# A change to a kernel

A Trainium2 kernel in raw Bass. Each change is traced through the code before it is run; then its result is given, and at the end why.

## The inputs

From the reference program:

~~~python
D_MODEL = 1024
BATCH = 1
SEQ = 512
DEPTH = 2
N_MIXERS = 2
N_SUBLAYERS = 3
ATTN_HEADS = 8
ATTN_HEAD_DIM = D_MODEL // (2 * ATTN_HEADS)
ATTN_V_DIM = 2 * ATTN_HEAD_DIM
Q_BLOCK = 128
NUM_BUCKETS = 32
MAX_DISTANCE = 128
HGRN_EXPAND = 128
HGRN_HEADS = D_MODEL // HGRN_EXPAND
HGRN_FORGET_DIM = HGRN_HEADS * HGRN_EXPAND
HGRN_HEAD_V = D_MODEL // HGRN_HEADS
HGRN_CHUNK = 64
D_FF = 2816
N_ATTN_LAYERS = (DEPTH + 1) // 2
N_HGRN_LAYERS = DEPTH // 2
EPS = 1e-6
DEPTH_2 = 1
GLA_HEADS = 4
GLA_DK = 48
GLA_DV = 96
GLA_GATE_RANK = 16
GLA_GATE_NORM = 16.0
GLA_CHUNK = 64
DSA_HEADS = 6
DSA_DH = 64
IDX_HEADS = 4
IDX_DIM = 32
TOPK_MAX = 256
QUERY_BLOCK = 128
POOL_GROUPS = 4
POOL_GC = 64
POOL_WINDOWS = (2, 4, 8, 16)
REL_BUCKETS = 32
REL_MAX_DIST = 128
GLA_W = GLA_HEADS * GLA_DV
DSA_W = DSA_HEADS * DSA_DH
POOL_W = POOL_GROUPS * POOL_GC
D_MIX = GLA_W + DSA_W + POOL_W
IN_COLS = sum(IN_SIZES)
_drawn_inputs = setup_inputs
def setup_inputs(seed=0):
    out = dict(first_inputs(seed))
    for name, value in second_inputs(seed + 1).items():
        if name != "x":
            out[name + "_2"] = value
    return out
def setup_inputs(seed=0):
    import zlib
    import numpy as np
    out = dict(_drawn_inputs(seed))
    spreads = {}
    factors = {'norm_g': 4.046,
     'attn_q_gain': 8.0,
     'attn_k_gain': 8.0,
     'attn_subln_gain': 8.0,
     'hgrn_out_gain': 25.08,
     'gla_gate_b_2': 18.137,
     'gla_norm_g_2': 22.685,
     'rel_bias_2': 64.0,
     'pool_scale_2': 18.654,
     'norm_g_2': 3.616,
     'gla_gate_w2_2': 3.954}
    for name, (base, spread) in spreads.items():
        noise = np.random.default_rng([zlib.crc32(name.encode()), seed]).standard_normal(out[name].shape)
        drawn = base * np.exp(spread * noise) if base else spread * noise
        out[name] = jnp.asarray(drawn.astype(out[name].dtype))
    for name, factor in factors.items():
        out[name] = (out[name] * factor).astype(out[name].dtype)
    return out
~~~

## The kernel

This version passes the check below. Parts that the changes do not touch are left out, as marked.

~~~python
from contextlib import ExitStack
import concourse.bass as bass
from concourse import mybir
P = 128
T = 512
D = 1024
KD = D // P
TT = T // P
FF = 2816
KF = FF // P
KH = KF // 2
SLOT = KH * P
EPS = 1e-6
HEADS = 8
HD = 64
LEVELS = 7
GH, GK, GV = 4, 48, 96
DH = 6
IH = 4
TOPK = 128
LAMBDA_INIT = 0.2
NEG = -1.0e30
LOW = -3.0e38
ALU = mybir.AluOpType
ACT = mybir.ActivationFunctionType
F32 = mybir.dt.float32
F32R = mybir.dt.float32r
AX_X = mybir.AxisListType.X
SIZES = (("gq", 192), ("gk", 192), ("gv", 384), ("gz", 16), ("ggate", 384), ("dq", 384), ("dk", 384),
# ... lines 30 to 51 left out
SECOND = second_blocks()
NATURAL = ("gv", "dv")
UP, DOWN = 2 * KF, 2 * KD
FIRST = {}
# ... lines 56 to 60 left out
BLOCKS = _at
def tiles_of(n):
    for f in ("F0", "F1", "F2", "F3"):
        if FIRST[f] + UP <= n < FIRST[f] + UP + DOWN:
            return KH
    return 9 if n >= FIRST["OUT"] else KD
class Line:
    def __init__(self, eng, own):
        self.eng, self.own, self.count, self.last, self.i, self.per = eng, own, {}, None, None, {}
    def __call__(self, ins, sem=None):
        sem = sem or self.own
        ins.then_inc(sem, 1)
        self.count[sem.name] = self.count.get(sem.name, 0) + 1
        self.last = sem
        return ins
    def value(self, sem):
        n = self.count.get(sem.name, 0)
        per = self.per.get(sem.name, 0)
        return self.i * per + n if self.i is not None and per else n
    def settle(self):
        if self.last is not None:
            self.eng.wait_ge(self.last, self.value(self.last))
# ... lines 83 to 96 left out
def program(nc, x, c, ada_w, ada_b, norm_g, ffn_w_in, ffn_w_down, attn_w_qkv, attn_w_o, attn_q_gain,
# ... lines 98 to 101 left out
    with ctx:
        def sb(name, shape, dt=F32, where=ctx):
            return where.enter_context(nc.sbuf_tensor(name, shape, dt))
        def sem(name):
            return ctx.enter_context(nc.semaphore(name))
# ... lines 107 to 112 left out
        ada = sb("ada", [P, 4, D])
        ada_sum = sb("ada_sum", [P, D])
        ident = sb("ident", [P, P])
        ones = sb("ones", [P, P])
# ... lines 117 to 120 left out
        cact = sb("cact", [P, KD])
# ... lines 122 to 124 left out
        sumsq = sb("sumsq", [P, T])
# ... lines 126 to 128 left out
        tmp = sb("tmp", [P, 4, T])
# ... lines 130 to 161 left out
        masks = sb("masks", [P, 8, P], F32, ph)
        hE, hqE, hkE, hP = (ada[:, i, :].rearrange("p (a n) -> p a n", n=T) for i in range(4))
        heG, hqG = tmp[:, 2, :], tmp[:, 3, :]
        hkd = sb("hkd", [P, T], F32, ph)
        hkn = sb("hkn", [P, T], F32, ph)
        hst = (rows[:, 0, :], rows[:, 1, :], hkn[:, 3 * P:4 * P])
        ho = ada_sum[:, 0:T]
        zero = ada_sum[:, T:2 * T]
        reset = ada_sum[:, 0:T]
        ph.close()
        ph = ExitStack()
# ... lines 173 to 181 left out
        s2 = sb("s2", [P, 3, 1, T], F32, ph)
        spare = ada[:, :, :].rearrange("p a (b n) -> p (a b) n", n=T)
        work, at2 = spare[:, 0:6, :], spare[:, 6:8, :]
        o2 = ada_sum[:, :].rearrange("p (a n) -> p a n", n=T)
        gE = s2[:, :, 0, :]
        poolw = sb("poolw", [P, 2, P], F32, ph)
# ... lines 188 to 194 left out
        B = [ctx.enter_context(nc.psum_tensor(f"bank{i}", [P, T], F32)) for i in range(8)]
        bias_dram = nc.dram_tensor("bias_scratch", (2, 8, P, 640), F32)
# ... lines 197 to 201 left out
        used = sem("used")
        ada_used = sem("ada_used")
        ada_done = sem("ada_done")
        setup = sem("setup")
        setup2 = sem("setup2")
# ... lines 207 to 212 left out
        sum_ready = sem("sum_ready")
        rms_ps = sem("rms_ps")
        rstd_ready = sem("rstd_ready")
        t_ready = sem("t_ready")
        hhi_ready = sem("hhi_ready")
# ... lines 218 to 295 left out
        def norm_col(i, j):
            return cols[:, 0, 8 * i + j:8 * i + j + 1]
        C_C, C_HG, C_LB, C_SUB, C_PS, C_QG, C_KG, C_GB, C_GN, C_AB = 64, 72, 80, 88, 89, 91, 92, 93, 95, 96
        L_EPS, L_ONE, L_NLAM, L_ZERO = 0, 1, 2, 3
# ... lines 300 to 313 left out
        def plus(i, per, base):
            return base if i is None else i * per + base
        HORDER = [("q", j) for j in range(8)] + [("v", j) for j in range(8)] + \
                 [("g", j) for j in range(8)] + [("f", j) for j in range(8)]
        HCOL = {"q": 0, "f": 1, "v": 2, "g": 3}
        FFN = (("F0", 0, 0, 3, 6), ("F1", 0, 1, 9, 9), ("F2", 1, 0, 0, 0), ("F3", 1, 1, 0, 0))
        def landings(n):
            total = 0
            for m in range(n % 4, n + 1, 4):
                if m >= FIRST["OUT"]:
                    total += 2
                elif m >= FIRST["P2"]:
                    total += len(SECOND[m - FIRST["P2"]][2])
                else:
                    total += 1
            return 16 * total
        def tmp_out(t):
            return tmp[:, 2 * (t % 2):2 * (t % 2) + 2, :]
        def load_ada(pool, q, kk, l, col, i=None):
            if q or kk >= 4:
                pool.wait_ge(ada_used, plus(i, 8, 8 * q + kk - 3))
            pool.dma_start(ada[:, kk % 4, :], ada_v[l, kk, :, col])\
                .then_inc((ada_landed if q < 3 else ada_landed_sw)[kk % 4], 16)
        def ada_loads(pool, q0, parts):
            with pool.Fori(0, parts) as i:
                for kk in range(8):
                    load_ada(pool, q0, kk, q0 // 9, bass.ds(plus(i, D, (q0 % 9) * D), D), i)
        def hgrn_pool(pool, line):
            g = nc.gpsimd
# ... lines 343 to 366 left out
        def level_at(n):
            return n // LEVELS * (LEVELS + 1) + n % LEVELS + 1
        def pv_h(h):
            return HEADS * TT + h
        def bias_tiles(act, dst, m, heads):
            src = bass.AP(tensor=bias_dram, offset=m * 8 * P * 640 + P - 1, ap=[[639, P], [P * 640, heads], [1, T]])
            act.dma_start(dst, src).then_inc(toep_in, 16)
        def split_hi(act, line, n, i=None):
            if n >= BLOCKS:
                return
            k = tiles_of(n)
            base = landings(n)
            act.wait_ge(landed[n % 4], plus(i, 16, base))
            if n >= 2:
                act.wait_ge(used, plus(i, 4, n - 1))
            if k == 9:
                line(nc.scalar.activation(w_hi[0:GV, n % 2, 0:GH * P], raw[0:GV, n % 4, 0:GH * P], ACT.Copy))
                line(nc.scalar.activation(w_hi[:, n % 2, GH * P:9 * P], raw[:, n % 4, GH * P:9 * P], ACT.Copy), hi_ready)
            else:
                line(nc.scalar.activation(w_hi[:, n % 2, 0:k * P], raw[:, n % 4, 0:k * P], ACT.Copy), hi_ready)
        def split_lo(dve, line, n, i=None):
            if n >= BLOCKS:
                return
            k = tiles_of(n)
            dve.wait_ge(hi_ready, plus(i, 4, n + 1))
            if k == 9:
                line(nc.vector.tensor_tensor(w_lo[0:GV, n % 2, 0:GH * P], raw[0:GV, n % 4, 0:GH * P],
                                             w_hi[0:GV, n % 2, 0:GH * P].bitcast(F32), ALU.subtract))
                line(nc.vector.tensor_tensor(w_lo[:, n % 2, GH * P:9 * P], raw[:, n % 4, GH * P:9 * P],
                                             w_hi[:, n % 2, GH * P:9 * P].bitcast(F32), ALU.subtract), lo_ready)
            else:
                line(nc.vector.tensor_tensor(w_lo[:, n % 2, 0:k * P], raw[:, n % 4, 0:k * P],
                                             w_hi[:, n % 2, 0:k * P].bitcast(F32), ALU.subtract), lo_ready)
        def residual_dve(dve, line, n, j, i=None):
            jj = plus(i, 2, j)
            dve.wait_ge(used, plus(i, 4, n + 1))
            bank = B[j % 2]
            xj = xT[:, bass.ds(jj, 1), :].rearrange("p a n -> p (a n)") if i is not None else xT[:, j, :]
            gc = gate_col[:, bass.ds(jj, 1)] if i is not None else gate_col[:, j:j + 1]
            line(nc.vector.scalar_tensor_tensor(out=xj, in0=bank[:, :], scalar=gc, in1=xj,
                                                op0=ALU.mult, op1=ALU.add), x_ready)
            dve.wait_ge(sq_ready, line.value(x_ready))
            line(nc.vector.tensor_tensor(sumsq[:, :], sumsq[:, :], sq[:, :], ALU.add), sum_ready)
        def residual_act(act, line, count, j, i=None):
            jj = plus(i, 2, j)
            act.wait_ge(x_ready, plus(i, 2, count))
            xj = xT[:, bass.ds(jj, 1), :].rearrange("p a n -> p (a n)") if i is not None else xT[:, j, :]
            line(nc.scalar.activation(sq[:, :], xj, ACT.Square), sq_ready)
        def product(pe, n, out_ap, xs, i=None, waits=None, rows_of=None):
# ... lines 416 to 428 left out
        H_TILES = [(h_hi[:, k, :], h_lo[:, k, :]) for k in range(KD)]
# ... lines 430 to 455 left out
        def norm_pe(pe, m):
            pe.wait_ge(sum_ready, KD * (m + 1))
            nc.tensor.matmul(B[5][:, :], ones[:, :], sumsq[:, :], start=True, stop=True).then_inc(rms_ps, 1)
        def norm_act(act, line, m, after):
            nc.scalar.preload_act_table_set("natural_log_exp_and_others")
            act.wait_ge(rms_ps, m + 1)
            line(nc.scalar.activation(lnt[:, :], B[5][:, :], ACT.Ln, bias=eps_c, scale=1.0 / D))
            line.settle()
            line(nc.scalar.activation(rstd[:, :], lnt[:, :], ACT.Exp, scale=-0.5), rstd_ready)
            if after:
                nc.scalar.preload_act_table(after)
            if m == 7:
                return
            for j in range(KD):
                act.wait_ge(t_ready, KD * m + j + 1)
                shift = mod[:, 24 * m + j:24 * m + j + 1] if m < 6 else small[:, 7:8]
                line(nc.scalar.activation(h_hi[:, j, :], tmp[:, j % 4, :], ACT.Identity, bias=shift), hhi_ready)
        def norm_dve(dve, line, m):
            if m < 6:
                line(nc.vector.tensor_scalar(scale_col[:, :], mod[:, 24 * m + 8:24 * m + 16], 1.0, None, ALU.add))
                line(nc.vector.tensor_scalar(gate_col[:, :], mod[:, 24 * m + 16:24 * m + 24],
                                             1.0 if m % 3 == 1 else 0.5, None, ALU.mult))
                line.settle()
                line(nc.vector.tensor_tensor(scale_col[:, :], scale_col[:, :], cols[:, 0, 8 * m:8 * m + 8], ALU.mult))
            else:
                line(nc.vector.tensor_copy(scale_col[:, :], cols[:, 0, 8 * m:8 * m + 8]))
                line(nc.vector.memset(gate_col[:, :], 1.0))
            dve.wait_ge(rstd_ready, m + 1)
            line(nc.vector.memset(sumsq[:, :], 0.0))
            line.settle()
            if m == 7:
                return
            def lower(j):
                dve.wait_ge(hhi_ready, KD * m + j + 1)
                shift = mod[:, 24 * m + j:24 * m + j + 1] if m < 6 else small[:, 7:8]
                line(nc.vector.scalar_tensor_tensor(out=h_lo[:, j, :], in0=tmp[:, j % 4, :], scalar=shift,
                                                    in1=h_hi[:, j, :].bitcast(F32), op0=ALU.add,
                                                    op1=ALU.subtract), h_ready)
            for j in range(KD):
                if j >= 4:
                    dve.wait_ge(h_ready, KD * m + j - 3)
                line(nc.vector.scalar_tensor_tensor(out=tmp[:, j % 4, :], in0=xT[:, j, :],
                                                    scalar=scale_col[:, j:j + 1], in1=rstd[:, :],
                                                    op0=ALU.mult, op1=ALU.mult), t_ready)
                if j:
                    lower(j - 1)
            lower(KD - 1)
        NORM_OF = {"F0": 0, "QKV": 1, "F1": 2, "F2": 3, "HIN": 4, "F3": 5, "P2": 6}
        RES_OF = {"F0": 1, "WO": 2, "F1": 3, "F2": 4, "HO": 5, "F3": 6, "OUT": 7}
        def ffn_pe(pe, name, fidx, q0, parts):
            n0 = FIRST[name]
            hb = KD * NORM_OF[name]
            def up(n, i, m, with_ada):
                for s in range(2):
                    pe.wait_ge(g_ready, plus(i, 2, 1 + KF * fidx + 2 * m + s))
                    for b in range(2):
                        product(pe, n + 2 * s + b, B[2 * s + b][:, :], H_TILES, i,
                                (h_ready, hb + 1) if s == b == 0 else None)
                if with_ada:
                    ada_pe(pe, q0 + m, i)
            if parts:
                with pe.Fori(0, parts) as i:
                    up(n0, i, 0, True)
            with pe.Fori(0, KF // 2 - parts) as i:
                up(n0 + 4 * parts, i, parts, False)
            pe.wait_ge(g_ready, 2 + KF * (fidx + 1))
            xb = KD * RES_OF[name]
            with pe.Fori(0, KD // 2) as i:
                for s in range(2):
                    pe.wait_ge(x_ready, plus(i, 2, xb + s - 1))
                    bank = B[s][:, :]
                    for b in range(2):
                        n = n0 + UP + 2 * s + b
                        pe.wait_ge(lo_ready, plus(i, 4, n + 1))
                        for k in range(KH):
                            f = b * KH + k
                            wh, wl = w_hi[:, n % 2, k * P:(k + 1) * P], w_lo[:, n % 2, k * P:(k + 1) * P]
                            nc.tensor.matmul(bank, wh, g_hi[:, f, :], start=(f == 0), stop=False)
                            nc.tensor.matmul(bank, wh, g_lo[:, f, :], start=False, stop=False)
                            last = nc.tensor.matmul(bank, wl, g_hi[:, f, :], start=False, stop=(f == KF - 1))
                        last.then_inc(used, 1)
        def ada_pe(pe, q, i=None):
            pe.wait_ge(ada_used, plus(i, 8, 8 * q + 8))
            for j in range(KD):
                col = B[4][:, bass.ds(plus(i, 8, 8 * q + j), 1)] if i is not None else B[4][:, 8 * q + j:8 * q + j + 1]
                last = nc.tensor.matmul(col, ada_sum[:, j * P:(j + 1) * P], ones[:, 0:1], start=True, stop=True)
            last.then_inc(ada_done, 1)
        def ada_dve(dve, line, q, kk, i=None):
            if q < 3:
                dve.wait_ge(ada_landed[kk % 4], 16 * (2 * q + kk // 4 + 1))
            else:
                dve.wait_ge(ada_landed_sw[kk % 4], plus(i, 32, 16 * (2 * (q - 3) + kk // 4 + 1)))
            if kk == 0:
                if q or i is not None:
                    dve.wait_ge(ada_done, plus(i, 1, q))
                line(nc.vector.tensor_scalar(ada_sum[:, :], ada[:, 0, :], cact[:, 0:1], None, ALU.mult), ada_used)
            else:
                dve.wait_ge(ada_used, plus(i, 8, 8 * q + kk))
                line(nc.vector.scalar_tensor_tensor(out=ada_sum[:, :], in0=ada[:, kk % 4, :],
                                                    scalar=cact[:, kk:kk + 1], in1=ada_sum[:, :],
                                                    op0=ALU.mult, op1=ALU.add), ada_used)
        def ada_take(dve, line, q0, parts):
            dve.wait_ge(ada_done, q0 + parts)
            a, b = 8 * q0, 8 * (q0 + parts)
            m = min(b, P)
            if a < m:
                line(nc.vector.tensor_tensor(mod[:, a:m], B[4][:, a:m], cols[:, 1, a:m], ALU.add))
            if b > P:
                line(nc.vector.tensor_tensor(mod[:, P:b], B[4][:, P:b], cols[:, 0, C_AB:C_AB + b - P], ALU.add))
            line.settle()
        def ffn_act(act, line, name, fidx, parts):
            n0 = FIRST[name]
            def up(n, i, m):
                for s in range(2):
                    split_hi(act, line, n + 2 * s + 1, i)
                    split_hi(act, line, n + 2 * s + 2, i)
                    f0 = KF * fidx + 2 * m + s
                    act.wait_ge(used, plus(i, 4, n + 2 * s + 2))
                    if f0:
                        act.wait_ge(gt_ready, plus(i, 2, f0))
                    line(nc.scalar.activation(sq[:, :], B[2 * s][:, :], ACT.Silu), silu_ready)
                    act.wait_ge(gt_ready, plus(i, 2, f0 + 1))
                    fi = g_hi[:, bass.ds(plus(i, 2, 2 * m + s), 1), :].rearrange("p a n -> p (a n)")
                    line(nc.scalar.activation(fi, tmp[:, s, :], ACT.Copy), ghi_ready)
            if n0 == 0:
                up(n0, None, 0)
            k = 1 if n0 == 0 else 0
            line.loop(k, KF // 2 - 1, lambda i: up(n0 + 4 * k, i, k), ((hi_ready, 4), (silu_ready, 2), (ghi_ready, 2)))
            up(n0 + 4 * (KF // 2 - 1), None, KF // 2 - 1)
            xb = KD * RES_OF[name]
            def down(n, i, m):
                for s in range(2):
                    split_hi(act, line, n + 2 * s + 1, i)
                    split_hi(act, line, n + 2 * s + 2, i)
                    residual_act(act, line, xb + 2 * m + s + 1, 2 * m + s, i)
            line.loop(0, KD // 2 - 1, lambda i: down(n0 + UP, i, 0), ((hi_ready, 4), (sq_ready, 2)))
            down(n0 + UP + 4 * (KD // 2 - 1), None, KD // 2 - 1)
        def ffn_dve(dve, line, name, fidx, q0, parts):
            n0 = FIRST[name]
            def up(n, i, m, with_ada):
                for s in range(2):
                    split_lo(dve, line, n + 2 * s + 1, i)
                    if with_ada:
                        for kk in ((0, 1, 2), (5, 6, 7))[s]:
                            ada_dve(dve, line, q0 + m, kk, i)
                    split_lo(dve, line, n + 2 * s + 2, i)
                    f0 = KF * fidx + 2 * m + s
                    dve.wait_ge(silu_ready, plus(i, 2, f0 + 1))
                    dve.wait_ge(g_ready, plus(i, 2, f0 + 2))
                    line(nc.vector.tensor_tensor(tmp[:, s, :], sq[:, :], B[2 * s + 1][:, :], ALU.mult), gt_ready)
                    if with_ada:
                        for kk in ((3, 4), ())[s]:
                            ada_dve(dve, line, q0 + m, kk, i)
                    dve.wait_ge(ghi_ready, plus(i, 2, f0 + 1))
                    f = bass.ds(plus(i, 2, 2 * m + s), 1)
                    line(nc.vector.tensor_tensor(g_lo[:, f, :].rearrange("p a n -> p (a n)"), tmp[:, s, :],
                                                 g_hi[:, f, :].rearrange("p a n -> p (a n)").bitcast(F32),
                                                 ALU.subtract), g_ready)
            per = ((lo_ready, 4), (gt_ready, 2), (g_ready, 2))
            line.loop(0, parts, lambda i: up(n0, i, 0, True), per + ((ada_used, 8),))
            line.loop(parts, KF // 2 - 1, lambda i: up(n0 + 4 * parts, i, parts, False), per)
            up(n0 + 4 * (KF // 2 - 1), None, KF // 2 - 1, False)
            if parts:
                ada_take(dve, line, q0, parts)
            def down(n, i, m):
                for s in range(2):
                    split_lo(dve, line, n + 2 * s + 1, i)
                    split_lo(dve, line, n + 2 * s + 2, i)
                    residual_dve(dve, line, n + 2 * s + 1, 2 * m + s, i)
            line.loop(0, KD // 2 - 1, lambda i: down(n0 + UP, i, 0), ((lo_ready, 4), (x_ready, 2), (sum_ready, 2)))
            down(n0 + UP + 4 * (KD // 2 - 1), None, KD // 2 - 1)
        def back_pe(pe, name, ybase, tiles, rows_of=None, pair=None):
            xb = KD * RES_OF[name]
            for j in range(KD):
                if j >= 2:
                    pe.wait_ge(x_ready, xb + j - 1)
                if j == 0:
                    pe.wait_ge(y_ready, ybase)
                xs = [tuple(half[0:(rows_of[k] if rows_of else P)] for half in (pair or y_pair)(k)) for k in range(tiles)]
                product(pe, FIRST[name] + j, B[j % 2][:, :], xs, rows_of=rows_of)
        def back_act(act, line, name):
            for j in range(KD):
                split_hi(act, line, FIRST[name] + j + 1)
                residual_act(act, line, KD * RES_OF[name] + j + 1, j)
        def back_dve(dve, line, name):
            for j in range(KD):
                split_lo(dve, line, FIRST[name] + j + 1)
                residual_dve(dve, line, FIRST[name] + j, j)
        def score_bank(u, comps, cc):
            return B[3 + (cc if comps == 2 else u % 2)]
        def rows_pe(pe, base, heads, comps, q_of, k_of, v_of, o_rows, ready, extra):
            n = heads * TT
            at = at1 if comps == 2 else at2
            def step(u):
                if u < n:
# ... lines 651 to 657 left out
                    for cc in range(comps):
                        last = nc.tensor.matmul(score_bank(u, comps, cc)[:, 0:w], q_of(h, cc)[:, i * P:(i + 1) * P],
                                                k_of(h, cc)[:, 0:w], start=True, stop=True)
                    last.then_inc(S_ps, 1)
                if 2 <= u < n + 2:
# ... lines 663 to 689 left out
        def a_of(comps):
            return s1 if comps == 2 else s2
        def m_col(u, cc):
            return small[:, 24 + 2 * (u % 3) + cc:25 + 2 * (u % 3) + cc]
        def l_col(u, cc):
            return small[:, 32 + 2 * (u % 3) + cc:33 + 2 * (u % 3) + cc]
# ... lines 696 to 741 left out
            def step(u):
                if u < n:
                    maxima(u)
                if 1 <= u < n + 1:
                    weights(u - 1)
                for lag, f in extra:
                    if u >= lag and u - lag < n and (u - lag) % TT == TT - 1:
                        f((u - lag) // TT)
# ... lines 750 to 774 left out
        DRAIN = 10
        def head_out_act(act, line, m, osb, osq, pv):
            act.wait_ge(pv_done, pv)
            if m:
                act.wait_ge(o_ss, m)
                act.wait_ge(y_t, m)
            line(nc.scalar.activation(osb, B[6][:, :], ACT.Copy))
            line(nc.scalar.activation(osq, B[6][:, :], ACT.Square), o_sq)
        def head_rs_act(act, line, m, bank, ors):
            act.wait_ge(o_ss, m + 1)
            if m:
                act.wait_ge(y_t, m)
            line(nc.scalar.activation(ors, bank[:, :], ACT.Ln, bias=eps_c, scale=1.0 / P))
            line.settle()
            line(nc.scalar.activation(ors, ors, ACT.Exp, scale=-0.5), o_rs)
        def head_hi_act(act, line, m, hi, y):
            act.wait_ge(y_t, m + 1)
            line(nc.scalar.activation(hi, y, ACT.Copy), y_hi)
        def head_out_dve(dve, line, m, osb, gain, ors, y, gate=None, y1=None):
            dve.wait_ge(o_rs, m + 1)
            dve.wait_ge(y_ready, m)
            if gate is None:
                line(nc.vector.scalar_tensor_tensor(out=y, in0=osb, scalar=gain, in1=ors,
                                                    op0=ALU.mult, op1=ALU.mult), y_t)
            else:
                line(nc.vector.scalar_tensor_tensor(out=y1, in0=osb, scalar=gain, in1=ors,
                                                    op0=ALU.mult, op1=ALU.mult))
                line.settle()
                line(nc.vector.tensor_tensor(y, y1, gate, ALU.mult), y_t)
        def head_lo_dve(dve, line, m, hi, lo, y):
            dve.wait_ge(y_hi, m + 1)
            line(nc.vector.tensor_tensor(lo, y, hi.bitcast(F32), ALU.subtract), y_ready)
        O2 = 2 * HEADS + GH
        STEP_AT = (0, 1, 3, 4)
        def passes(heads, blocks, steps_at):
            out, u = [], 0
            for g in range(heads + 1):
                for half in range(2 * blocks):
                    b = g * blocks + half // 2 if g < heads else None
                    st = None
                    if g and half in steps_at:
                        st, u = u, u + 1
                    out.append((b, half % 2, st))
            return out
        def attention_pe(pe):
            n0 = FIRST["QKV"]
            def sums(h):
                pe.wait_ge(o_sq, h + 1)
                if h:
                    pe.wait_ge(o_rs, h)
                nc.tensor.matmul(B[7][:, :], ones[:, :], osq1[:, :], start=True, stop=True).then_inc(o_ss, 1)
            def aux(b):
                pe.wait_ge(headsq, b + 1)
                if b:
                    pe.wait_ge(headrs, b)
                if b % 3 < 2:
                    nc.tensor.matmul(B[2][:, :], halves[:, :], sq[:, :], start=True, stop=True).then_inc(headss, 1)
                else:
                    for c_ in range(TT):
                        s = slice(c_ * P, (c_ + 1) * P)
                        last = nc.tensor.transpose(B[2][:, s], avT[:, s], ident[:, :])
                    last.then_inc(headss, 1)
            def ready(pe, h):
                pe.wait_ge(headn, 2 * h + 2)
                pe.wait_ge(headrs, 3 * h + 3)
# ... lines 840 to 842 left out
            for b, half, st in passes(HEADS, 3, STEP_AT):
                if b is not None:
                    if half == 0 and b >= 2:
                        pe.wait_ge(headsq, b - 1)
                    product_part(pe, n0 + b, B[b % 2], half, (h_ready, KD + 1) if b == 0 else None)
                    if half == 0 and b:
                        aux(b - 1)
                if b is None and st == TT * (HEADS - 1):
                    aux(3 * HEADS - 1)
                if st is not None:
                    step(st)
            for u in range(HEADS * TT, HEADS * TT + DRAIN):
# ... lines 855 to 870 left out
            def copy(b):
                h = b // 3
                act.wait_ge(used, n0 + b + 1)
                if b:
                    act.wait_ge(headss, b)
                if h >= 2:
                    act.wait_ge(S_ps, TT * (h - 1))
                if b % 3 < 2:
                    line(nc.scalar.activation((aq, ak)[b % 3][:, h % 2, :], B[b % 2][:, :], ACT.Copy))
                    line(nc.scalar.activation(sq[:, :], B[b % 2][:, :], ACT.Square), headsq)
                else:
                    line(nc.scalar.activation(avT[:, :], B[b % 2][:, :], ACT.Copy), headsq)
# ... lines 883 to 901 left out
            def norm(b):
                if b % 3 == 2:
                    return
                dst = (aq, ak)[b % 3][:, (b // 3) % 2, :]
                gain = qg_c if b % 3 == 0 else cols[:, 0, C_KG:C_KG + 1]
                dve.wait_ge(headrs, b + 1)
                line(nc.vector.scalar_tensor_tensor(out=dst, in0=dst, scalar=gain, in1=rstd[:, :],
                                                    op0=ALU.mult, op1=ALU.mult), headn)
# ... lines 910 to 924 left out
        def value_in(act, line, m, bank):
            if m >= 2:
                act.wait_ge(vt_ps, m - 1)
            line(nc.scalar.activation(tmp[:, m % 2, :], bank[:, :], ACT.Copy), epi_free)
        def value_turn(pe, m, copied):
            pe.wait_ge(epi_free, copied)
            if m >= 2:
                pe.wait_ge(vt_out, m - 1)
            for c_ in range(TT):
                s = slice(c_ * P, (c_ + 1) * P)
                last = nc.tensor.transpose(B[6 + m % 2][:, s], tmp[:, m % 2, s], ident[:, :])
            last.then_inc(vt_ps, 1)
        def value_out(act, line, m, dst):
            act.wait_ge(vt_ps, m + 1)
            line(nc.scalar.activation(dst, B[6 + m % 2][:, :].rearrange("p (t n) -> p t n", n=P), ACT.Copy), vt_out)
        def hin_pe(pe):
            n0 = FIRST["HIN"]
            for b, (kind, j) in enumerate(HORDER):
                if 4 <= b < 28:
                    pe.wait_ge(epi_free, b - 3)
                elif b >= 28:
                    pe.wait_ge(f_arg, b - 27)
                product(pe, n0 + b, B[b % 4][:, :], H_TILES, waits=(h_ready, KD * 4 + 1) if b == 0 else None)
                if b and HORDER[b - 1][0] == "v":
                    value_turn(pe, HORDER[b - 1][1], b)
# ... lines 950 to 1007 left out
        def hgrn_pe(pe):
# ... lines 1009 to 1028 left out
            def output(h, v):
                n = h * nlev + v
                if v == 0:
                    if h:
                        pe.wait_ge(o_sq, HEADS + h)
                    nc.tensor.matmul(B[6][:, :], ones[:, :], zero[:, :], start=True, stop=False, skip_group_check=True)
                pe.wait_ge(lv_P, n + 1)
                for c_ in range(TT):
                    s = slice(c_ * P, (c_ + 1) * P)
                    last = nc.tensor.matmul(B[6][:, s], hv[:, c_, h * P:(h + 1) * P], hP[:, n % 2, s],
                                            start=False, stop=False, skip_group_check=True)
                last.then_inc(lv_O, 1)
            for h in range(HEADS):
# ... lines 1042 to 1070 left out
                if h:
                    pe.wait_ge(o_rs, HEADS + h)
                nc.tensor.matmul(B[7][:, :], ones[:, :], sq[:, :], start=True, stop=True).then_inc(o_ss, 1)
        def hgrn_act(act, line):
            def finish_a(h):
                head_out_act(act, line, HEADS + h, ho[:, :], sq[:, :], pv_h(h) + 1)
                head_rs_act(act, line, HEADS + h, B[7], rstd[:, :])
            def finish_b(h):
                head_hi_act(act, line, HEADS + h, h_hi[:, h, :], tmp[:, 0, :])
# ... lines 1080 to 1111 left out
            def dist(h, v):
                n = h * LEVELS + v
                if n >= 2:
                    dve.wait_ge(lv_k, n - 1)
                    dve.wait_ge(lv_q, n - 1)
                half = 1 << v
                Gv = hG[:, h, :].rearrange("p (b w) -> p b w", w=2 * half)
                ref = Gv[:, :, half - 1:half].broadcast_to((P, T // (2 * half), 2 * half))
                line(nc.vector.tensor_tensor(hE[:, n % 2, :].rearrange("p (b w) -> p b w", w=2 * half), Gv, ref,
                                             ALU.subtract), lv_D)
            def query(h, v):
                n = h * LEVELS + v
                dve.wait_ge(lv_E, n + 1)
                if n >= 2:
                    dve.wait_ge(lv_S, level_at(n - 2))
                line(nc.vector.tensor_tensor(hqE[:, n % 2, :], hq[:, h, :], hE[:, n % 2, :], ALU.mult), lv_q)
            def mask(h, v):
                n = h * nlev + v
                dve.wait_ge(lv_S, n + 1)
                if n >= 2:
                    dve.wait_ge(lv_O, n - 1)
                m = masks[:, v:v + 1, :].broadcast_to((P, TT, P))
                line(nc.vector.tensor_tensor(hP[:, n % 2, :].rearrange("p (c t) -> p c t", t=P),
                                             B[n % 2][:, :].rearrange("p (c t) -> p c t", t=P), m, ALU.mult), lv_P)
            def finish(h):
                head_out_dve(dve, line, HEADS + h, ho[:, :], cols[:, 0, C_HG + h:C_HG + h + 1], rstd[:, :], tmp[:, 0, :],
                             hg[:, h, :], tmp[:, 1, :])
                head_lo_dve(dve, line, HEADS + h, h_hi[:, h, :], h_lo[:, h, :], tmp[:, 0, :])
# ... lines 1140 to 1167 left out
        GATES = ("ggate", "dgate", "pgate")
# ... lines 1169 to 1201 left out
        def y_pair(k):
            return (h_hi[:, k, :], h_lo[:, k, :]) if k < KD else (y8_hi[:, :], y8_lo[:, :])
        def y_act(act, line, m, tile, r=P):
            act.wait_ge(y_t, m + 1)
            line(nc.scalar.activation(y_pair(tile)[0][0:r], tmp[0:r, 0, :], ACT.Copy), y_hi)
        def y_dve(dve, line, m, tile, r=P):
            dve.wait_ge(y_hi, m + 1)
            hi, lo = y_pair(tile)
            line(nc.vector.tensor_tensor(lo[0:r], tmp[0:r, 0, :], hi[0:r].bitcast(F32), ALU.subtract), y_ready)
        def values_before(b):
            return HEADS + sum(kind in NATURAL for kind, _, _ in SECOND[:b])
        def second_pe(pe):
# ... lines 1214 to 1230 left out
            for t in range(2):
# ... lines 1232 to 1257 left out
                for r in range(2):
# ... lines 1259 to 1275 left out
                    if h:
                        pe.wait_ge(o_rs, M2 + h)
                    t_.matmul(B[3][:, :], ones[0:GV, :], sq[0:GV, :], start=True, stop=True).then_inc(o_ss, 1)
            for t in range(2):
                pe.wait_ge(pl_d, t + 1)
                t_.matmul(B[2][:, :] if t else B[5][:, :], poolw[:, t, :], work[:, 4 + t, :],
                          start=True, stop=True).then_inc(pl_y, 1)
            pe.wait_ge(y_ready, M2 + GH + 2)
            for i in range(1, TT):
# ... lines 1285 to 1368 left out
            def out_pair(h):
                if h % 2 == 0:
                    return
                act.wait_ge(pv_done, PV2 + GH + TT * (h + 1))
                act.wait_ge(y_t, M2 + GH + 2 + h // 2)
                line(s_.activation(o2[:, (h // 2) % 2, :], B[6][:, :], ACT.Copy), o_sq)
            def hi_pair(h):
                if h % 2:
                    y_act(act, line, M2 + GH + 2 + h // 2, 4 + h // 2)
# ... lines 1378 to 1380 left out
        def second_dve(dve, line):
            v_ = nc.vector
            n0 = FIRST["P2"]
            for b in range(len(SECOND)):
                split_lo(dve, line, n0 + b + 1)
            dve.wait_ge(gl_z, 1)
            dve.wait_ge(phase_const, 2)
# ... lines 1388 to 1499 left out
            def gate_pair(h):
                if h % 2 == 0:
                    return
                m = M2 + GH + 2 + h // 2
                dve.wait_ge(o_sq, O2 + h // 2 + 1)
                dve.wait_ge(y_ready, m)
                line(v_.tensor_tensor(tmp[:, 0, :], o2[:, (h // 2) % 2, :], z["dgate"][:, h // 2, :], ALU.mult), y_t)
            def lo_pair(h):
                if h % 2:
                    y_dve(dve, line, M2 + GH + 2 + h // 2, 4 + h // 2)
# ... lines 1510 to 1513 left out
        def _(sp):
            sp.dma_start(x_rows[:, :, :], x[0].rearrange("(t p) d -> p t d", p=P)).then_inc(setup2, 16)
            def slot(n, k):
                return raw[:, n % 4, 0:k * P].rearrange("p (k n) -> p k n", n=P)
            def load(n, src, i=None, k=KD):
                if n >= 4 or i is not None:
                    sp.wait_ge(lo_ready, plus(i, 4, n - 3))
                sp.dma_start(slot(n, k), src).then_inc(landed[n % 4], 16)
            for q in range(3):
                for kk in range(8):
                    load_ada(sp, q, kk, 0, slice(q * D, (q + 1) * D))
            def feed_forward(name, l, s, q0, parts):
                n0 = FIRST[name]
                def up(n, i, m, with_ada):
                    for b in range(4):
                        col = bass.ds(plus(i, 2 * P, m * 2 * P + (b // 2) * P + (b % 2) * FF), P)
                        load(n + b, up_v[l, s, :, :, col], i)
                k = 0
                if n0 == 0:
                    up(0, None, 0, True)
                    k = 1
                if parts > k:
                    with sp.Fori(0, parts - k) as i:
                        up(n0 + 4 * k, i, k, True)
                    k = parts
                with sp.Fori(0, KF // 2 - k) as i:
# ... lines 1540 to 1543 left out
            def plain(name, view, count, width=None):
                with sp.Fori(0, count // 4) as i:
                    for b in range(4):
                        load(FIRST[name] + b, view[:, :, bass.ds(plus(i, 4 * P, b * P), P)], i)
# ... lines 1548 to 1556 left out
            for b, (kind, j) in enumerate(HORDER):
                col = HCOL[kind] * D + j * P
                load(FIRST["HIN"] + b, hin_v[0][:, :, col:col + P])
            plain("HO", ho_v[0], KD)
            feed_forward(*FFN[3])
            extra = 0
            for b, (kind, t, pieces) in enumerate(SECOND):
                n = FIRST["P2"] + b
                sp.wait_ge(lo_ready, n - 3)
                for m, (col, width, at) in enumerate(pieces):
                    sp.dma_start(slot(n, KD)[:, :, at:at + width],
                                 in2_v[0][:, :, col:col + width]).then_inc(landed[n % 4], 16)
            for j in range(KD):
                n = FIRST["OUT"] + j
# ... lines 1571 to 1583 left out
        def _(pool):
# ... lines 1585 to 1592 left out
            line.settle()
            line(g.memset(ones[:, :], 1.0))
            line.settle()
            line(g.memset(halves[:, :], 0.0))
# ... lines 1597 to 1615 left out
            def small_load(dst, src):
                pool.dma_start(dst, src).then_inc(setup, 16)
# ... lines 1618 to 1638 left out
            small_load(lamb[:, :, :], attn_lambda[0].rearrange("(a r) d -> a r d", a=1).broadcast_to((P, 4, HD)))
            ada_loads(pool, 3, 6)
            ada_loads(pool, 9, 9)
            hgrn_pool(pool, line)
            pool.wait_ge(used, FIRST["P2"])
            second_pool(pool, line)
        @block.scalar
        def _(act):
            line = Line(act, act_own)
            s = nc.scalar
            act.wait_ge(const_ready, 1)
            act.wait_ge(cols_ready, 1)
            line(s.activation(cact[:, :], cols[:, 0, C_C:C_C + 8], ACT.Silu), cact_ready)
            act.wait_ge(cols_ready, 2)
            nc.scalar.preload_act_table_set("natural_log_exp_and_others")
            line(s.activation(small[:, 44:46], small[:, 42:44], ACT.Exp), cact_ready)
            line(s.activation(small[:, 48:56], small[:, 8:16], ACT.Exp), cact_ready)
            act.wait_ge(bias_sb, 4)
            for m, heads in ((0, HEADS), (1, DH)):
                act.dma_start(bias_dram.ap()[m, 0:heads, :, :],
                              bias_row[0:heads, m:m + 1, :].broadcast_to((heads, P, 640))).then_inc(bias_out, 16)
            for j in range(KD):
                act.wait_ge(x_ready, j + 1)
                line(s.activation(sq[:, :], xT[:, j, :], ACT.Square), sq_ready)
            norm_act(act, line, 0, ACT.Silu)
            split_hi(act, line, 0)
            act.wait_ge(bias_out, 32)
            ffn_act(act, line, "F0", 0, 6)
            norm_act(act, line, 1, None)
            bias_tiles(act, toep1[:, :, :], 0, HEADS)
            attention_act(act, line)
            back_act(act, line, "WO")
            norm_act(act, line, 2, ACT.Silu)
            ffn_act(act, line, "F1", 1, 9)
            norm_act(act, line, 3, ACT.Silu)
            ffn_act(act, line, "F2", 2, 0)
            norm_act(act, line, 4, None)
            act.dma_start(masks[:, :, :], level_masks.rearrange("p (l t) -> p l t", t=P)).then_inc(toep_in, 16)
            hin_act(act, line)
            hgrn_act(act, line)
            back_act(act, line, "HO")
            norm_act(act, line, 5, ACT.Silu)
            ffn_act(act, line, "F3", 3, 0)
            norm_act(act, line, 6, None)
            second_act(act, line)
            back_act(act, line, "OUT")
            norm_act(act, line, 7, None)
            for t in range(TT):
                act.wait_ge(fin_ps, t + 1)
                if t >= 2:
# ... lines 1689 to 1692 left out
        def _(dve):
# ... lines 1694 to 1703 left out
            line(v.tensor_scalar(qg_c, cols[:, 0, C_QG:C_QG + 1], HD ** -0.5, None, ALU.mult))
            line(v.tensor_scalar(subg_c, cols[:, 0, C_SUB:C_SUB + 1], 1.0 - LAMBDA_INIT, None, ALU.mult))
            for col in (41, 46):
                line(v.memset(small[:, col:col + 1], 0.0), g_ready)
            line.settle()
            line(v.memset(small[:, 47:48], 0.0), cols_ready)
            for m, heads in ((0, HEADS), (1, DH)):
                dve.wait_ge(bias_ps, 2 * m + 1)
                line(v.tensor_copy(bias_row[0:heads, m, 0:T], B[0 + m][0:heads, :]), bias_sb)
                dve.wait_ge(bias_ps, 2 * m + 2)
                line(v.tensor_copy(bias_row[0:heads, m, T:640], B[2 + m][0:heads, 0:P]), bias_sb)
            dve.wait_ge(cact_ready, 3)
            line(v.tensor_tensor(small[:, 56:57], small[:, 45:46], small[:, 44:45], ALU.subtract))
            line(v.reciprocal(small[:, 16:24], small[:, 48:56]))
            line.settle()
            line(v.tensor_scalar(nlam_c, small[:, 56:57], LAMBDA_INIT, None, ALU.subtract))
            line(v.tensor_tensor(small[:, 48:56], small[:, 48:56], small[:, 16:24], ALU.mult))
            line.settle()
            line(v.tensor_tensor(lb_c, small[:, 48:56], small[:, 48:56], ALU.subtract))
            line.settle()
            line(v.tensor_scalar(lb1_c, lb_c, -1.0, 1.0, ALU.mult, ALU.add))
            for j in range(KD):
                dve.wait_ge(x_turned, j + 1)
                line(v.tensor_copy(xT[:, j, :], B[j % 4][:, :]), x_ready)
                dve.wait_ge(sq_ready, j + 1)
                line(v.tensor_tensor(sumsq[:, :], sumsq[:, :], sq[:, :], ALU.add), sum_ready)
            for q in range(3):
                for kk in range(8):
                    ada_dve(dve, line, q, kk)
            ada_take(dve, line, 0, 3)
            norm_dve(dve, line, 0)
            split_lo(dve, line, 0)
            dve.wait_ge(bias_out, 32)
            ffn_dve(dve, line, "F0", 0, 3, 6)
            norm_dve(dve, line, 1)
            attention_dve(dve, line)
            back_dve(dve, line, "WO")
            norm_dve(dve, line, 2)
            ffn_dve(dve, line, "F1", 1, 9, 9)
            norm_dve(dve, line, 3)
            ffn_dve(dve, line, "F2", 2, 0, 0)
            norm_dve(dve, line, 4)
            hin_dve(dve, line)
            hgrn_dve(dve, line)
            back_dve(dve, line, "HO")
            norm_dve(dve, line, 5)
            ffn_dve(dve, line, "F3", 3, 0, 0)
            norm_dve(dve, line, 6)
            second_dve(dve, line)
            back_dve(dve, line, "OUT")
            norm_dve(dve, line, 7)
            for j in range(KD):
                line(v.scalar_tensor_tensor(out=xT[:, j, :], in0=xT[:, j, :], scalar=scale_col[:, j:j + 1],
                                            in1=rstd[:, :], op0=ALU.mult, op1=ALU.mult), fin_t)
        @block.tensor
        def _(pe):
# ... lines 1760 to 1764 left out
            for m, heads in ((0, HEADS), (1, DH)):
                rb = table[:, 640 + 8 * m:640 + 8 * m + heads]
                t.matmul(B[0 + m][0:heads, :], rb, table[:, 0:T], start=True, stop=True).then_inc(bias_ps, 1)
                t.matmul(B[2 + m][0:heads, 0:P], rb, table[:, T:640], start=True, stop=True).then_inc(bias_ps, 1)
            pe.wait_ge(bias_sb, 4)
            pe.wait_ge(setup2, 16)
# ... lines 1771 to 1805 left out
def bucket_table():
    import math
    import numpy as np
    dist = 511 - np.arange(640)
    d = np.maximum(dist, 0)
    large = 16 + (np.log(np.maximum(d, 1).astype(np.float32) / 16) / math.log(128 / 16) * 16).astype(np.int32)
    bucket = np.where(d < 16, d, np.minimum(large, 31))
    bucket = np.where(dist < 0, 32, bucket)
    return (np.arange(33)[:, None] == bucket[None, :]).astype(np.float32)
def halving_masks():
    import numpy as np
    s, t = np.arange(128)[:, None], np.arange(128)[None, :]
    m = np.zeros((128, 8, 128), np.float32)
    for v in range(7):
        half = 1 << v
        m[:, v, :] = (s // (2 * half) == t // (2 * half)) & (s % (2 * half) < half) & (t % (2 * half) >= half)
    m[:, 7, :] = s == t
    return m.reshape(128, 1024)
def window_counts():
    import numpy as np
    w = np.array([[2, 4], [8, 16]], np.float32)
    out = np.zeros((128, 2, 16), np.float32)
    for t in range(2):
        for g in range(2):
            out[64 * g:64 * g + 64, t, :] = 1.0 / np.minimum(np.arange(16) + 1, w[t, g])
    return out
_INS = ['x', 'c', 'ada_w', 'ada_b', 'norm_g', 'ffn_w_in', 'ffn_w_down', 'attn_w_qkv', 'attn_w_o', 'attn_q_gain',
# ... lines 1833 to 1835 left out
def kernel(**inputs):
# ... lines 1837 to 1844 left out
    for name, a in feeds:
        arrays[f"in_{name}"] = a
        args.append(nc.dram_tensor(f"in_{name}", a.shape, _mybir.dt.from_np(a.dtype), kind="ExternalInput").ap())
    args.append(nc.dram_tensor("out_0", (1, T, D), F32, kind="ExternalOutput").ap())
# ... lines 1849 to 1852 left out
~~~

## The check

Each version is built for the chip and then run in the instruction-level simulator with its race detector on. The run must end, and the outputs must be finite and agree with the reference within bounds. A version can fail by a data race, a semaphore race, a deadlock, NaN or inf, wrong values, a read of memory that it has not written, or a refusal by the build. The simulator fills memory that was never written with NaN and refuses most reads of bytes that still belong to an earlier tile.

## Change 1, to the kernel above

~~~diff
--- before.py
+++ after.py
@@ -480,9 +480,10 @@
             else:
                 line(nc.vector.tensor_copy(scale_col[:, :], cols[:, 0, 8 * m:8 * m + 8]))
                 line(nc.vector.memset(gate_col[:, :], 1.0))
+            dve.wait_ge(rms_ps, m + 1)
+            line(nc.vector.memset(sumsq[:, :], 0.0))
+            line.settle()
             dve.wait_ge(rstd_ready, m + 1)
-            line(nc.vector.memset(sumsq[:, :], 0.0))
-            line.settle()
             if m == 7:
                 return
             def lower(j):
@@ -538,21 +539,26 @@
             pe.wait_ge(ada_used, plus(i, 8, 8 * q + 8))
             for j in range(KD):
                 col = B[4][:, bass.ds(plus(i, 8, 8 * q + j), 1)] if i is not None else B[4][:, 8 * q + j:8 * q + j + 1]
-                last = nc.tensor.matmul(col, ada_sum[:, j * P:(j + 1) * P], ones[:, 0:1], start=True, stop=True)
+                last = nc.tensor.matmul(col, ada_total(q)[:, j * P:(j + 1) * P], ones[:, 0:1], start=True, stop=True)
             last.then_inc(ada_done, 1)
+        def ada_total(q):
+            return tmp[:, 0:2, :].rearrange("p a n -> p (a n)") if q == 1 else ada_sum[:, :]
         def ada_dve(dve, line, q, kk, i=None):
+            total = ada_total(q)
             if q < 3:
                 dve.wait_ge(ada_landed[kk % 4], 16 * (2 * q + kk // 4 + 1))
             else:
                 dve.wait_ge(ada_landed_sw[kk % 4], plus(i, 32, 16 * (2 * (q - 3) + kk // 4 + 1)))
             if kk == 0:
-                if q or i is not None:
+                if q == 2:
+                    dve.wait_ge(ada_done, 1)
+                elif q > 2:
                     dve.wait_ge(ada_done, plus(i, 1, q))
-                line(nc.vector.tensor_scalar(ada_sum[:, :], ada[:, 0, :], cact[:, 0:1], None, ALU.mult), ada_used)
+                line(nc.vector.tensor_scalar(total, ada[:, 0, :], cact[:, 0:1], None, ALU.mult), ada_used)
             else:
                 dve.wait_ge(ada_used, plus(i, 8, 8 * q + kk))
-                line(nc.vector.scalar_tensor_tensor(out=ada_sum[:, :], in0=ada[:, kk % 4, :],
-                                                    scalar=cact[:, kk:kk + 1], in1=ada_sum[:, :],
+                line(nc.vector.scalar_tensor_tensor(out=total, in0=ada[:, kk % 4, :],
+                                                    scalar=cact[:, kk:kk + 1], in1=total,
                                                     op0=ALU.mult, op1=ALU.add), ada_used)
         def ada_take(dve, line, q0, parts):
             dve.wait_ge(ada_done, q0 + parts)
@@ -1660,8 +1666,8 @@
             for j in range(KD):
                 act.wait_ge(x_ready, j + 1)
                 line(s.activation(sq[:, :], xT[:, j, :], ACT.Square), sq_ready)
+            split_hi(act, line, 0)
             norm_act(act, line, 0, ACT.Silu)
-            split_hi(act, line, 0)
             act.wait_ge(bias_out, 32)
             ffn_act(act, line, "F0", 0, 6)
             norm_act(act, line, 1, None)
@@ -1725,14 +1731,15 @@
             for j in range(KD):
                 dve.wait_ge(x_turned, j + 1)
                 line(v.tensor_copy(xT[:, j, :], B[j % 4][:, :]), x_ready)
+                ada_dve(dve, line, 0, j)
                 dve.wait_ge(sq_ready, j + 1)
                 line(v.tensor_tensor(sumsq[:, :], sumsq[:, :], sq[:, :], ALU.add), sum_ready)
-            for q in range(3):
+            split_lo(dve, line, 0)
+            for q in (1, 2):
                 for kk in range(8):
                     ada_dve(dve, line, q, kk)
             ada_take(dve, line, 0, 3)
             norm_dve(dve, line, 0)
-            split_lo(dve, line, 0)
             dve.wait_ge(bias_out, 32)
             ffn_dve(dve, line, "F0", 0, 3, 6)
             norm_dve(dve, line, 1)
~~~

### Trace

1. The diff, hunk by hunk.
 - `norm_dve`: the `memset` of `sumsq` and its `settle` move ahead of the `rstd_ready` wait, behind a new wait `rms_ps >= m + 1`.
 - `ada_pe`: lhsT becomes `ada_total(q)`, which is `tmp[:, 0:2, :]` flattened for q == 1 and `ada_sum` otherwise. Output stays B[4].
 - `ada_dve`: the accumulator is `total`. The `ada_done` wait at kk == 0 is now `1` for q == 2, `plus(i, 1, q)` for q > 2, and none for q 0 and 1.
 - ACT setup: `split_hi(act, line, 0)` moves ahead of `norm_act(..., 0, ...)`. It touches `raw` slot 0, `w_hi` slot 0, `landed[0]` and `hi_ready`.
 - DVE setup: `ada_dve(dve, line, 0, j)` goes inside the `xT` loop, `split_lo(dve, line, 0)` goes between q = 0 and q = 1, and the loop runs over q = 1, 2.

2. `sumsq` in `norm_dve`. Does the clear come before the last read? The reader is `nc.tensor.matmul(B[5][:, :], ones[:, :], sumsq[:, :], ...).then_inc(rms_ps, 1)`. The increment sits on the matmul itself, and the Trainium skill's PSUM page says an engine-attached update fires on completion. For m = 0 the count is 1, for m = 7 it is 8. The memset's target is not read by ACT, whose `Ln` reads B[5]. The `settle` after it uses DVE's own semaphore at the current count, so the earlier `scale_col` and `gate_col` writes are covered as well. The `rstd_ready` wait still precedes the uses of `rstd`. Closed.

3. `ada_total` shape and legality. `tmp` is [P, 4, T], so `tmp[:, 0:2, :]` flattens to [128, 1024] fp32, the same shape as `ada_sum`. It is an SBUF operand, as a stationary matrix and as a DVE output. In the loops q is the Python integer `q0 + m`, with q0 = 3 or 9, so only the unrolled q = 1 selects `tmp`. No new space is taken. Closed.

4. Buffer reuse between q values. q = 0 writes `ada_sum` and PE reads it, giving `ada_done` = 1. q = 1 writes `tmp`, so it needs no wait on that reader. q = 2 rewrites `ada_sum` after `dve.wait_ge(ada_done, 1)`. q = 3 waits for `ada_done >= 3`. Does `norm_dve(0)` overwrite `tmp[:, 0, :]` while PE reads q = 1? `ada_take(dve, line, 0, 3)` first does `dve.wait_ge(ada_done, q0 + parts)`, which is 3. Closed. Whether any setup buffer aliases `tmp` or `ada_sum` lies in left-out lines, and nothing is concluded from that.

5. The first DVE loop with q = 0 inside.
 - j = 0: `ada_landed[0] >= 16`, write `ada_sum`, `ada_used` = 1.
 - j = 4: `ada_landed[0] >= 32`. SP's load for kk = 4 waits for `ada_used >= 8*0 + 4 - 3` = 1, already met.
 - j = 7: `ada_landed[3] >= 32`. SP's load for kk = 7 waits for 4, already met. After this `ada_used` = 8.

 Between trips DVE waits on `x_turned` and `sq_ready`. ACT produces `sq_ready` from `x_ready`, which is posted before `ada_dve` in the same trip. No cycle in this loop. Since `dve.wait_ge(cact_ready, 3)` stands earlier, `cact` is written.

6. Next on DVE: `split_lo(dve, line, 0)`. Its first act is `dve.wait_ge(hi_ready, plus(i, 4, n + 1))`, that is `hi_ready >= 1`. Who supplies it? `split_hi(act, line, 0)` on ACT, after the eight squares. It waits for `landed[0] >= landings(0)`; for n = 0 the loop has m = 0 only, so the value is 16. The new ACT place is reachable, because the squares need only `x_ready` up to 8. What increments `landed[0]`?

7. The source is SP's `sp.dma_start(slot(n, k), src).then_inc(landed[n % 4], 16)` inside `load`. For n = 0 it is called from `feed_forward`'s `up(0, None, 0, True)`. In the SP program the printed order is the `x_rows` DMA, then
 `for q in range(3): for kk in range(8): load_ada(sp, q, kk, 0, ...)`,
 and only then the definition and calls of `feed_forward`. So weight block 0 is issued after all 24 ada loads. Can those 24 be issued while DVE stands at `split_lo`?

8. `load_ada` waits `pool.wait_ge(ada_used, plus(i, 8, 8 * q + kk - 3))`. With `ada_used` at 8:
 - q = 1, kk = 0: needs 5, passes.
 - q = 1, kk = 3: needs 8, passes.
 - q = 1, kk = 4: needs 9, does not pass.
 - q = 2, kk = 7, the last: needs 20.

 `ada_used` is incremented only by `ada_dve` on DVE. The ninth increment is q = 1, kk = 0, which is now behind `split_lo(dve, line, 0)` in DVE's stream. Each engine runs its own instruction stream, so an unmet wait on SP holds back everything SP issues later.

9. Can another agent break the chain? Pool's `ada_loads(pool, 3, 6)` starts at q = 3 and waits for `ada_used >= 21`; it increments only `ada_landed_sw`. PE's `ada_pe(1)` would need `ada_used >= 16` and increments `ada_done`. `hi_ready` cannot come from elsewhere: block 0 is expected to make it 1, and ACT is itself held at `landed[0]`. A DMA on `landed[0]` from another queue would upset `landings(0)` = 16, the single load of block 0. None closes the gap.

10. Was this order safe before? `split_lo` stood after `ada_take`, when `ada_used` was 24. SP had passed its wait for 20 and issued block 0, so `hi_ready` could arrive. The ACT move alone would also be harmless: with DVE running through q = 2, SP would get to block 0. It is the DVE move that closes the cycle.

11. Weighing. The changes to `sumsq` and the second accumulator close on `rms_ps`, `ada_done >= 1` and `ada_done >= 3`. The moved `split_lo` gives a cycle on every schedule: DVE waits for `hi_ready` 1, ACT for `landed[0]` 16, SP for `ada_used` 9, and DVE alone can supply that. It falls before q = 1, so the first write of the ada sum into `tmp` is never reached. The forecast is a run that stops during setup with these engines waiting on each other.

Verdict before the run: it deadlocks (chance of passing: 2 in 100).

### Result

The version deadlocked.

~~~text
DeadlockException: Deadlock detected!
simulate(): machine quiescent with 54 timeline(s) still parked — deadlock:
  core 0 I-14167: parked on SemWait { wait: SyncWait { sync_type: semaphore, id: 115, ant_name: Some("ada_used"), wait_mode: sem_ge_reg, wait_value: None, wait_reg: Some("Pool_tmp_943") }, receive_overhead_ns: 8 }
  core 0 I-1453: parked on SemWait { wait: SyncWait { sync_type: semaphore, id: 100, ant_name: Some("landed0"), wait_mode: sem_ge_imm, wait_value: Some(16), wait_reg: None }, receive_overhead_ns: 8 }
  core 0 I-4148: parked on SemWait { wait: SyncWait { sync_type: semaphore, id: 112, ant_name: Some("hi_ready"), wait_mode: sem_ge_imm, wait_value: Some(1), wait_reg: None }, receive_overhead_ns: 7 }
[cut]
~~~

## Trying a fix

Steps 6 to 8 and 10 found this fault. The message's `hi_ready` wait for 1 is the moved `split_lo`, and its `landed0` wait for 16 is `split_hi`. The cut text omits SP's wait for 9; the printed `ada_used` wait is Pool's.

~~~diff
--- before.py
+++ after.py
@@ -1735,8 +1735,8 @@
                 dve.wait_ge(sq_ready, j + 1)
                 line(v.tensor_tensor(sumsq[:, :], sumsq[:, :], sq[:, :], ALU.add), sum_ready)
-            split_lo(dve, line, 0)
             for q in (1, 2):
                 for kk in range(8):
                     ada_dve(dve, line, q, kk)
+            split_lo(dve, line, 0)
             ada_take(dve, line, 0, 3)
             norm_dve(dve, line, 0)
~~~

DVE now raises `ada_used` to 24 before `split_lo`, so SP passes its last wait, for 20, and loads block 0; `split_hi` can then post `hi_ready`. The split still precedes `norm_dve`. The q = 1 write into `tmp` and PE's read of it now run for the first time. PE's read follows the write through `ada_used >= 16`, and `norm_dve`'s later writes to `tmp` follow the read through `ada_done >= 3`, but setup buffers and PE's setup order are left out, which is the remaining risk. Chance of passing: 84 in 100.

The patched version passed the check.

The run confirms that the cycle is gone and that the first two `ada` accumulators pass with their new waits; it was not run on a chip, and it tests no hunk alone. The patch cures the fault. It gives up the split of block 0 between q = 0 and q = 1, but keeps it ahead of `ada_take` and `norm_dve`. In the forecast, "its last wait, for 20" is the last of SP's ada loads; its weight loads wait on `lo_ready` later.

## Why change 1 failed

The rule comes from the code: streams that run in order stop for good when each waits for a count that only a later instruction of another can supply. The Trainium skill's page on debugging hangs lists unsatisfiable semaphore waits as a cause of hangs, so a chip would hang too (not run). Before the change, the loop over q = 0, 1 and 2 stood ahead of the call (`ada_take` and `norm_dve` too), so DVE had given every `ada_used` increment that SP's 24 ada loads wait for.

The trace in hindsight. The forecast of the trace was right. Step 8 decided it, on top of the ACT and SP links in steps 6 and 7. Step 4 left open whether a setup buffer aliases `tmp` or `ada_sum`, since those lines are left out; the patched version keeps the q = 1 sum in `tmp` and the check reports no conflict there. Step 9 leaned on `landings(0)` = 16 to exclude another DMA on `landed[0]`, an inference that the parked wait in the message supports. The claims of steps 2 and 4 about `sumsq` and the `ada_done` waits stand in the patched version without complaint.

To carry over. When a wait is moved earlier in one engine's stream, follow its producer back through every queue, including the loads issued ahead of the needed one, and check that none needs an increment that now comes after the moved wait.
